# A change to a kernel

A Trainium2 kernel in Tile for eight cores. Each change is traced through the code before it is run; then its result is given, and at the end why.

## The inputs

From the reference program:

~~~python
D_MODEL = 1024
BATCH = 1
SEQ = 512
DEPTH = 1
D_MIX = D_MODEL
CONV_CH = D_MIX // 2
CONV_GROUPS = 8
CONV_K = 3
ATT_HEADS = 8
ATT_W = D_MIX - CONV_CH
HEAD_DIM = ATT_W // ATT_HEADS
Q_BLOCK = 128
PROJ_COLS = 3 * CONV_CH + 3 * ATT_W + ATT_HEADS
PEER_HEADS = 8
N_KEYS = 128
N_EXPERTS = N_KEYS * N_KEYS
PEER_TOPK = 16
D_KEY = 256
TOKEN_CHUNK = 128
EPS = 1e-6
kernel_name = "hymba_conv_fox_peer_adaln_block"
_drawn_inputs = setup_float32
def setup_float32(seed: int = 0) -> dict:
    key = jax.random.key(0)
    ks = jax.random.split(key, 17)
    nrm = jax.random.normal
    f32 = jnp.float32
    return {
        "x": nrm(ks[0], (BATCH, SEQ, D_MODEL), f32),
        "c": nrm(ks[1], (BATCH, D_MODEL), f32),
        "w_ada": nrm(ks[2], (DEPTH, D_MODEL, 6 * D_MODEL), f32) * (0.5 * D_MODEL ** -0.5),
        "b_ada": 0.01 * nrm(ks[3], (DEPTH, 6 * D_MODEL), f32),
        "norm1_g": 1.0 + 0.02 * nrm(ks[4], (DEPTH, D_MODEL), f32),
        "w_in": nrm(ks[5], (DEPTH, D_MODEL, PROJ_COLS), f32) * D_MODEL ** -0.5,
        "b_fgate": jax.random.uniform(ks[6], (DEPTH, ATT_HEADS), f32, 1.0, 4.0),
        "conv_w": nrm(ks[7], (DEPTH, CONV_K, CONV_CH), f32) * CONV_K ** -0.5,
        "q_norm_g": 1.0 + 0.02 * nrm(ks[8], (DEPTH, HEAD_DIM), f32),
        "k_norm_g": 1.0 + 0.02 * nrm(ks[9], (DEPTH, HEAD_DIM), f32),
        "w_out": nrm(ks[10], (DEPTH, D_MIX, D_MODEL), f32) * D_MIX ** -0.5,
        "norm2_g": 1.0 + 0.02 * nrm(ks[11], (DEPTH, D_MODEL), f32),
        "w_peer_q": nrm(ks[12], (DEPTH, D_MODEL, PEER_HEADS * D_KEY), f32) * D_MODEL ** -0.5,
        "sub_keys_1": nrm(ks[13], (DEPTH, N_KEYS, D_KEY // 2), f32) * (D_KEY // 2) ** -0.5,
        "sub_keys_2": nrm(ks[14], (DEPTH, N_KEYS, D_KEY // 2), f32) * (D_KEY // 2) ** -0.5,
        "expert_u": nrm(ks[15], (DEPTH, N_EXPERTS, D_MODEL), f32) * D_MODEL ** -0.5,
        "expert_v": nrm(ks[16], (DEPTH, N_EXPERTS, D_MODEL), f32) * 0.5,
    }
def setup_float32(seed=0):
    import zlib
    import numpy as np
    out = dict(_drawn_inputs(seed))
    spreads = {}
    factors = {'b_ada': 3.659,
     'norm1_g': 4.715,
     'q_norm_g': 64.0,
     'k_norm_g': 64.0,
     'norm2_g': 39.632,
     'b_fgate': 16.799}
    for name, (base, spread) in spreads.items():
        noise = np.random.default_rng([zlib.crc32(name.encode()), seed]).standard_normal(out[name].shape)
        drawn = base * np.exp(spread * noise) if base else spread * noise
        out[name] = __import__('jax').numpy.asarray(drawn.astype(out[name].dtype))
    for name, factor in factors.items():
        out[name] = (out[name] * factor).astype(out[name].dtype)
    return out
def setup_inputs():
    return {k: jnp.asarray(v).astype(jnp.bfloat16) for k, v in setup_float32(0).items()}
~~~

## The kernel

This version passes the check below. Parts that the changes do not touch are left out, as marked.

~~~python
from concourse import mybir
import concourse.bass as bass
F = mybir.dt.float32
B = mybir.dt.bfloat16
U = mybir.dt.uint16
A = mybir.AluOpType
ACT = mybir.ActivationFunctionType
AX = mybir.AxisListType
NS = mybir.DependencyClass.NoSync
SH = ("core_a", "core_b", "hbm")
NEG = -3.0e38
EPS = 1e-6
def input_shard_spec():
    return {
        "w_ada": (None, None, SH),
        "b_ada": (None, SH),
        "b_fgate": (None, SH),
        "conv_w": (None, None, SH),
        "expert_u": (None, SH, None),
        "expert_v": (None, SH, None),
    }
def kernel(tc, ins, outs):
    nc = tc.nc
    V, S, P, T, D = nc.vector, nc.scalar, nc.gpsimd, nc.tensor, nc.sync
# ... lines 25 to 27 left out
    with tc.sbuf_pool(name="sb", bufs=1) as sb:
# ... lines 29 to 33 left out
        def st(shape, dt, name, tag=None, bufs=None, pool=None):
            kw = {}
            if bufs:
                kw["bufs"] = bufs
            return (pool or cur[0]).tile(shape, dt, name=name, tag=tag or name, **kw)
        def pt(shape, dt, name, tag, bufs):
            return cps_[0].tile(shape, dt, name=name, tag=tag, bufs=bufs)
        def gate(dma, mm, cls=mybir.DependencyClass.Sync):
            tc.add_manual_dep(dma.ins, mm.ins.name,
                              mybir.DependencyInfo(cls, mybir.DependencyReason.DATA),
                              reason="issue order")
# ... lines 45 to 48 left out
        PARTS = [(0, 0, 16), (1, 0, 16), (2, 0, 16), (3, 0, 8), (3, 8, 8)]
        yr = [st([128, 8, 8 * n], B, f"yr{i}") for i, (g, t0, n) in enumerate(PARTS)]
        finr = [st([8 * n, 8, 128], B, f"finr{i}") for i, (g, t0, n) in enumerate(PARTS)]
        identf = st([128, 128], F, "identf")
        identb = st([128, 128], B, "identb")
        onesf = st([128, 128], F, "onesf")
        onesb = st([128, 128], B, "onesb")
        P.memset(onesf[:], 1.0)
        P.affine_select(out=identf[:], in_=onesf[:], compare_op=A.is_equal, fill=0.0, base=0,
                        pattern=[[-1, 128]], channel_multiplier=1)
        V.tensor_copy(identb[:], identf[:])
        V.memset(onesb[:], 1.0)
        early = st([128, 16384], B, "early", tag="big0")
        wada = early[:, 0:6144].rearrange("p (k c) -> p k c", c=768)
        whi = [early[:, 6144 + n : 6144 + n + 1544].rearrange("p (k c) -> p k c", c=193) for n in (0, 1544)]
        wlo = [early[:, 9232 + n : 9232 + n + 1544].rearrange("p (k c) -> p k c", c=193) for n in (0, 1544)]
        early_cm = tc.sbuf_pool(name="early", bufs=1)
        cur[0] = early_pool = early_cm.__enter__()
        cur[0] = sb
        win = [early[:, 12320 + 1544 * i : 12320 + 1544 * i + 8 * (193 - i)].rearrange("p (k c) -> p k c", k=8)
               for i in range(2)]
        xbig = st([128, 8192], B, "xbig", tag="eut0")
        xn = [xbig[:, 2048 * i : 2048 * i + 2048].rearrange("p (a d) -> p a d", a=2) for i in range(2)]
        xT = xbig[:, 4096:8192].rearrange("p (k t) -> p k t", t=512)
        vec = st([32, 128], B, "vec")
        n2v = st([8, 128], B, "n2v")
        S.dma_start(out=vec[0:8, :], in_=ins["c"][0, :].rearrange("(k p) -> k p", p=128))
        wada_v = ins["w_ada"][0, :, :].rearrange("(k p) c -> p k c", p=128)
        for q, eng in enumerate((D, S, D)):
            eng.dma_start(out=wada[:, :, 256 * q : 256 * q + 256], in_=wada_v[:, :, 256 * q : 256 * q + 256])
        P.dma_start(out=vec[16:22, :], in_=ins["b_ada"][0, :].rearrange("(k p) -> k p", p=128))
        P.dma_start(out=vec[8:16, :], in_=ins["norm1_g"][0, :].rearrange("(k p) -> k p", p=128))
# ... lines 81 to 85 left out
        wfg = st([128, 8], B, "wfg")
# ... lines 87 to 97 left out
        gq = st([64, 1], B, "gq")
        gk = st([64, 1], B, "gk")
        cw = st([64, 3], B, "cw")
        bfg = st([128, 1], B, "bfg")
        skn = st([128, 2, 128], B, "skn")
        P.dma_start(out=gq[:], in_=ins["q_norm_g"][0, :].rearrange("(p o) -> p o", o=1))
        P.dma_start(out=gk[:], in_=ins["k_norm_g"][0, :].rearrange("(p o) -> p o", o=1))
        P.dma_start(out=bfg[:], in_=ins["b_fgate"][:, :].to_broadcast([128, 1]))
        cmask = st([128, 128], B, "cmask")
        P.memset(cmask[:], 0.0)
        P.affine_select(out=cmask[:], in_=cmask[:], compare_op=A.is_ge, fill=-1.0e30, base=0,
                        pattern=[[-1, 128]], channel_multiplier=1)
        Ut = st([128, 128], F, "Ut")
        P.affine_select(out=Ut[:], in_=onesf[:], compare_op=A.is_ge, fill=0.0, base=0,
                        pattern=[[1, 128]], channel_multiplier=-1)
# ... lines 113 to 117 left out
        P.affine_select(out=bmask[:], in_=bmask[:], compare_op=A.is_ge, fill=0.0, base=0,
                        pattern=[[-16, 8], [0, 16]], channel_multiplier=1)
        P.affine_select(out=bmask[:], in_=bmask[:], compare_op=A.is_ge, fill=0.0, base=15,
                        pattern=[[16, 8], [0, 16]], channel_multiplier=-1)
        self_ = st([128, 16], F, "self_")
        selb = st([128, 16], B, "selb")
        cur[0] = early_pool
        qk = st([128, 4, 2, 65], F, "qk")
        gqk = st([65, 1], F, "gqk")
        V.memset(qk[:, :, 0, 64], 1.0)
        V.memset(gqk[64:65, :], 1.0)
        vf = st([128, 30], F, "vf", pool=sb)
        vps = pt([128, 8], B, "vps", "b", 1)
        T.transpose(vps[:], vec[0:8, :], identb[0:8, 0:8])
        V.tensor_copy(vf[:, 0:8], vps[:])
        sc32 = st([128, 8], F, "sc32")
        sce = st([128, 8], F, "sce")
# ... lines 135 to 153 left out
        imods = V.tensor_tensor(mods[:], mod0[:], mps[:, :, 1], A.add)
# ... lines 155 to 159 left out
        with coll as cc:
            cc.remote_dma_broadcast_einops(modall[:], mods[:], remote_sem=cc.sems[0], repeat="R p f -> S p R f")
            cc.wait_inc(cc.sems[0], 16, acquire=[modall[:]])
            mv = modall[:].rearrange("p r i -> p (r i)")
            sh1, sc1, g1 = mv[:, 0:8], mv[:, 8:16], mv[:, 16:24]
            sh2, scl2, g2 = mv[:, 24:32], mv[:, 32:40], mv[:, 40:48]
            ssx = st([128, 4], F, "ssx")
            xsq = st([128, 2, 1024], B, "xsq")
            for i in range(4):
                tp = pt([128, 8, 128], B, "xtp", "eu"[i % 2], 1)
                for kt in range(8):
                    xt = T.transpose(tp[:, kt, :], xn[i // 2][:, i % 2, kt * 128 : kt * 128 + 128], identb[:])
                    gate(xt, imp, NS)
                if i % 2 == 0:
                    S.activation(xT[:, :, i * 128 : i * 128 + 128], tp[:], ACT.Copy)
                else:
                    gate(V.tensor_copy(xT[:, :, i * 128 : i * 128 + 128], tp[:]), imods, NS)
            def rsqrt_small(dst, src, mean, nm, newton, after=None):
                a = st(list(src.shape), F, nm + "a")
                r0 = st(list(src.shape), F, nm + "r")
                t0 = st(list(src.shape), F, nm + "t")
                first = V.tensor_scalar(a[:], src, mean, EPS, A.mult, A.add)
                if after is not None:
                    gate(first, after, NS)
                S.activation(r0[:], a[:], ACT.Ln)
                if not newton:
                    return S.activation(dst, r0[:], ACT.Exp, scale=-0.5)
                S.activation(r0[:], r0[:], ACT.Exp, scale=-0.5)
                V.tensor_tensor(t0[:], r0[:], r0[:], A.mult)
                V.tensor_tensor(t0[:], t0[:], a[:], A.mult)
                V.tensor_scalar(t0[:], t0[:], -0.5, 1.5, A.mult, A.add)
                V.tensor_tensor(dst, t0[:], r0[:], A.mult)
            A1 = st([128, 8], F, "A1")
            A2 = st([128, 8], F, "A2", pool=sb)
            ia1 = V.scalar_tensor_tensor(A1[:], sc1, 1.0, vf[:, 8:16], A.add, A.mult)
            eun = st([128, 16, 1024], B, "eun", tag="big1", pool=sb)
            eu_v = ins["expert_u"][0, :, :].rearrange("(k p) d -> p k d", p=128)
# ... lines 197 to 200 left out
            D.dma_start(out=wout[64:128, :, :], in_=ins["w_out"][0, 512:1024, :].rearrange("(s p) d -> p s d", p=64))
            gate(P.dma_start(out=cw[:], in_=ins["conv_w"][0, :, :].rearrange("k p -> p k")), ia1)
            gate(P.dma_start(out=n2v[:], in_=ins["norm2_g"][0, :].rearrange("(k p) -> k p", p=128)), ia1)
            gate(P.dma_start(out=skn[:, 0, :], in_=ins["sub_keys_1"][0, :, :]), ia1)
            gate(P.dma_start(out=skn[:, 1, :], in_=ins["sub_keys_2"][0, :, :]), ia1)
            sh1b = st([128, 8, 2], B, "sh1b")
            V.tensor_copy(sh1b[:, :, 0], sh1)
            ilo = V.tensor_tensor(sh1b[:, :, 1], sh1, sh1b[:, :, 0], A.subtract)
            NC = (193, 192)
            def fold(w):
                for kt in range(8):
                    last = S.activation(whi[w][:, kt, 0 : NC[w]], win[w][:, kt, :], ACT.Copy, scale=A1[:, kt : kt + 1])
                    V.scalar_tensor_tensor(wlo[w][:, kt, 0 : NC[w]], win[w][:, kt, :], A1[:, kt : kt + 1],
                                           whi[w][:, kt, 0 : NC[w]], A.mult, A.subtract)
                return last
            def project(pp, w, kts):
                for kt in kts:
                    for wt in (whi, wlo):
                        for i in range(4):
                            T.matmul(pp[i // 2][:, i % 2, :], lhsT=xT[:, kt, i * 128 : i * 128 + 128],
                                     rhs=wt[w][:, kt, 0 : NC[w]],
                                     start=(kt == 0 and wt is whi and i % 2 == 0), stop=(kt == 7 and wt is wlo),
                                     skip_group_check=True)
            def shift(w, tag):
                a = pt([128, 193], F, "shps", tag, 1)
                for kt in range(8):
                    T.matmul(a[0:2, 0 : NC[w]], lhsT=sh1b[:, kt, :], rhs=win[w][:, kt, :], start=(kt == 0), stop=(kt == 7))
                b = st([2, 193], F, f"shw2{w}")
                if w:
                    S.activation(b[:, 0 : NC[w]], a[0:2, 0 : NC[w]], ACT.Copy)
                else:
                    V.tensor_copy(b[:, 0 : NC[w]], a[0:2, 0 : NC[w]])
                yield
                d = pt([128, 193], F, "shpb", tag, 1)
                T.matmul(d[:, 0 : NC[w]], lhsT=onesf[0:2, :], rhs=b[:, 0 : NC[w]], start=True, stop=True)
                e = st([128, 193], F, f"shw{w}")
                S.activation(e[:, 0 : NC[w]], d[:, 0 : NC[w]], ACT.Copy)
                yield e
            def eu_transpose(et, tag, nb, dve, after=None):
                tpe = pt([128, 8, 128], B, "tpe", tag, nb)
                for kt in range(8):
                    T.transpose(tpe[:, kt, :], eun[:, et, kt * 128 : kt * 128 + 128], identb[:])
                dst = euT[et // 8][:, et % 8, :, :]
                ie = V.tensor_copy(dst, tpe[:]) if dve else S.activation(dst, tpe[:], ACT.Copy)
                if after is not None:
                    gate(ie, after, NS)
            euT = [None, st([128, 8, 8, 128], B, "euT1", pool=sb, tag="eut1")]
            V.tensor_copy(win[0][:, :, 192], wfg[:])
            ppa = [pt([128, 2, 193], F, f"ppa{i}", "a", 2) for i in range(2)]
            ppb = [pt([128, 2, 192], F, f"ppb{i}", "d", 2) for i in range(2)]
            ifold = fold(0)
            for i in range(4):
                x_i = xn[i // 2][:, i % 2, :]
                if i % 2 == 0:
                    gate(S.activation(xsq[:, i % 2, :], x_i, ACT.Square, accum_out=ssx[:, i : i + 1]), ifold, NS)
                else:
                    gate(V.scalar_tensor_tensor(xsq[:, i % 2, :], x_i, 1.0, x_i, A.mult, A.mult,
                                                accum_out=ssx[:, i : i + 1]), ilo, NS)
            rinv = st([128, 4], F, "rinv")
            rsqrt_small(rinv[:], ssx[:], 1.0 / 1024, "rx", True, after=ilo)
            fold(1)
            spm_cm.__exit__(None, None, None)
            order = tc.manual_schedule(engines={mybir.EngineType.SP, mybir.EngineType.PE})
            order.__enter__()
            project(ppa, 0, range(3))
            sha, shb = shift(0, "c"), shift(1, "e")
            next(sha)
            project(ppa, 0, range(3, 5))
            next(shb)
            project(ppa, 0, range(5, 6))
            shwa = next(sha)
            project(ppa, 0, range(6, 7))
            shwb = next(shb)
            project(ppa, 0, range(7, 8))
            Pa = st([128, 4, 193], F, "Pa")
            Pc = st([128, 4, 192], F, "Pc")
            for i in range(4):
                V.scalar_tensor_tensor(Pa[:, i, :], ppa[i // 2][:, i % 2, :], rinv[:, i : i + 1], shwa[:], A.mult, A.add)
            project(ppb, 1, range(3))
            n2p = pt([128, 8], B, "n2p", "u", 1)
            T.transpose(n2p[:], n2v[:], identb[0:8, 0:8])
            project(ppb, 1, range(3, 4))
            hp = tc.high_priority(offset=260)
            hp.__enter__()
            qsq = st([128, 4, 2, 64], F, "qsq")
            qkv_v = Pa[:, :, 0:128].rearrange("p i (w d) -> p i w d", w=2)
            qss = st([128, 8], F, "qss")
            V.tensor_tensor(qsq[:], qkv_v, qkv_v, A.mult)
            V.tensor_reduce(qss[:], qsq[:].rearrange("p i w d -> p (i w) d"), AX.X, A.add)
            zf = st([128, 4], F, "zf")
            lf = st([128, 4], F, "lf")
            V.tensor_tensor(zf[:], Pa[:, :, 192], bfg[:].to_broadcast([128, 4]), A.add)
            V.scalar_tensor_tensor(lf[:], zf[:], -1.0, zf[:], A.mult, A.min)
            S.activation(lf[:], lf[:], ACT.Exp)
            S.activation(lf[:], lf[:], ACT.Ln, bias=1.0)
            qr = st([128, 8], F, "qr")
            rsqrt_small(qr[:], qss[:], 1.0 / 64, "rq", True)
            V.scalar_tensor_tensor(lf[:], zf[:], 0.0, lf[:], A.min, A.subtract)
            V.tensor_tensor(qk[:, :, :, 0:64], qkv_v,
                            qr[:].rearrange("p (i w) -> p i w", w=2).unsqueeze(3).to_broadcast([128, 4, 2, 64]), A.mult)
            fps = pt([128, 4], F, "fps", "c", 1)
            T.matmul(fps[:], lhsT=Ut[:], rhs=lf[:], start=True, stop=False)
            for n in (3, 2, 1):
                T.matmul(fps[:, 4 - n : 4], lhsT=onesf[:], rhs=lf[:, 0:n], start=False, stop=(n == 1))
            S.activation(qk[:, :, 1, 64], fps[:], ACT.Copy, scale=-1.0)
            project(ppb, 1, range(4, 5))
            qT = st([128, 512], F, "qT")
            kT = st([128, 512], F, "kT")
            gkf = st([64, 1], F, "gkf")
            P.tensor_scalar(gkf[:], gk[:], 0.125, None, A.mult)
            P.tensor_tensor(gqk[0:64, :], gq[:], gkf[:], A.mult)
            qps = pt([128, 512], F, "qps", "b", 1)
            for i in range(4):
                T.transpose(qps[0:65, 128 * i : 128 * i + 128], qk[:, i, 0, :], identf[:])
            V.tensor_scalar(qT[0:65, :], qps[0:65, :], gqk[:, 0:1], None, A.mult)
            kps = pt([128, 512], F, "kps", "c", 1)
            for i in range(4):
                T.transpose(kps[0:65, 128 * i : 128 * i + 128], qk[:, i, 1, :], identf[:])
            S.activation(kT[0:65, :], kps[0:65, :], ACT.Copy)
            vb = st([128, 4, 64], B, "vb")
            S.activation(vb[:], Pa[:, :, 128:192], ACT.Copy)
            project(ppb, 1, range(5, 6))
            pT = st([128, 4, 512], B, "pT")
            ysend = st([128, 8, 64], B, "ysend")
            s3 = pt([128, 512], F, "sps3", "a", 2)
            s20 = pt([128, 512], F, "sps2", "a", 2)
            s1 = pt([128, 256], F, "sps1", "e", 1)
            sps = [s20[:, 384:512], s1[:], s20[:, 0:384], s3[:]]
            pbs = {}
            def scores(i):
                n = 128 * (i + 1)
                T.matmul(sps[i], lhsT=qT[0:65, 128 * i : 128 * i + 128], rhs=kT[0:65, 0:n], start=True, stop=False,
                         skip_group_check=True)
                T.matmul(sps[i][:, n - 128 : n], lhsT=identb[:], rhs=cmask[:], start=False, stop=True,
                         skip_group_check=True)
            def softmax(i):
                n = 128 * (i + 1)
                nm = st([128, 1], F, "nm", bufs=2)
                V.tensor_reduce(nm[:], sps[i], AX.X, A.max, negate=True)
                pe = st([128, 512], F, "pe", bufs=2)
                zz = st([128, 1], F, "zz", bufs=2)
                S.activation(pe[:, 0:n], sps[i], ACT.Exp, bias=nm[:, 0:1], accum_out=zz[:])
                V.reciprocal(zz[:], zz[:])
                pb = st([128, 512], B, "pb", bufs=2)
                V.tensor_scalar(pb[:, 0:n], pe[:, 0:n], zz[:, 0:1], None, A.mult)
                pbs[i] = pb
            def probs_t(i):
                tp = pt([128, 4, 128], B, "tp", "b", 1)
                for j in range(i + 1):
                    T.transpose(tp[:, j, :], pbs[i][:, 128 * j : 128 * j + 128], identb[:])
                S.activation(pT[:, 0 : i + 1, 128 * i : 128 * i + 128], tp[:, 0 : i + 1, :], ACT.Copy)
            def values(i):
                for j in range(i + 1):
                    T.matmul(psY[64:128, 128 * i : 128 * i + 128], lhsT=vb[:, j, :],
                             rhs=pT[:, j, 128 * i : 128 * i + 128], start=(j == 0), stop=(j == i))
                yv = psY[64:128, 128 * i : 128 * i + 128].rearrange("p (r t) -> p r t", t=64)
                V.tensor_copy(ysend[64:128, 2 * i : 2 * i + 2, :], yv)
            for i in (3, 2, 0):
                scores(i)
            softmax(3)
            softmax(2)
            project(ppb, 1, range(6, 7))
            scores(1)
            softmax(1)
            softmax(0)
            probs_t(3)
            project(ppb, 1, range(7, 8))
            psY = pt([128, 512], F, "psY", "c", 1)
            for i in range(4):
                V.scalar_tensor_tensor(Pc[:, i, :], ppb[i // 2][:, i % 2, :], rinv[:, i : i + 1], shwb[:, 0:192], A.mult, A.add)
            zc = st([128, 4, 64], F, "zc")
            P.tensor_tensor(zc[:], Pc[:, :, 64:128], Pc[:, :, 128:192], A.mult)
            values(3)
            probs_t(2)
            hp.__exit__(None, None, None)
            eu_transpose(15, "u", 1, True)
            values(2)
            probs_t(1)
            eu_transpose(14, "d", 2, False)
            values(1)
            probs_t(0)
            zps = pt([128, 512], F, "zps", "e", 1)
            for i in range(4):
                T.transpose(zps[0:64, 128 * i : 128 * i + 128], zc[:, i, :], identf[:])
            values(0)
            cps = pt([128, 512], F, "cps", "d", 2)
            for i in range(4):
                T.transpose(cps[0:64, 128 * i : 128 * i + 128], Pc[:, i, 0:64], identf[:])
            cwf = st([64, 3], F, "cwf")
            P.tensor_copy(cwf[:], cw[:])
            za = st([64, 512], F, "za")
            with tc.high_priority(offset=200):
                S.activation(za[:], zps[0:64, :], ACT.Copy, scale=cwf[:, 2:3])
                V.scalar_tensor_tensor(za[:, 1:512], zps[0:64, 0:511], cwf[:, 1:2], za[:, 1:512], A.mult, A.add)
                V.scalar_tensor_tensor(za[:, 2:512], zps[0:64, 0:510], cwf[:, 0:1], za[:, 2:512], A.mult, A.add)
                V.tensor_tensor(ysend[0:64, :, :].rearrange("p r t -> p (r t)"), za[:], cps[0:64, :], A.mult)
            cc.remote_dma_broadcast_einops(
                yrecv[:].rearrange("p r c -> p (r c)"), ysend[:].rearrange("p r t -> p (r t)"),
                remote_sem=cc.sems[1], rearrange="R p (S c) -> S p (R c)")
            cc.wait_inc(cc.sems[1], 16, acquire=[yrecv[:]])
# ... lines 401 to 410 left out
            V.tensor_copy(skT[:], skp[:])
            eu_transpose(11, "d", 2, False)
            eu_transpose(10, "d", 2, True)
            V.tensor_reduce(self_[:], identf[:].rearrange("p (h t) -> p t h", t=16), AX.X, A.add)
            V.tensor_copy(selb[:], self_[:])
            V.tensor_copy(vf[:, 22:30], n2p[:])
            V.scalar_tensor_tensor(A2[:], scl2, 1.0, vf[:, 22:30], A.add, A.mult)
            wq = st([128, 8, 2048], B, "wq", pool=sb, tag="big0")
            wq_v = ins["w_peer_q"][0, :, :].rearrange("(k p) c -> p k c", p=128)
# ... lines 420 to 436 left out
            eu2 = {}
            def eu_early(et, tag, nb):
                tpe = pt([128, 8, 128], B, "tpe", tag, nb)
                for kt in range(8):
                    T.transpose(tpe[:, kt, :], eun[:, et, kt * 128 : kt * 128 + 128], identb[:])
                eu2[et] = tpe
            def eu_evac(et, eng, after):
                dst = euT[et // 8][:, et % 8, :, :]
                gate(V.tensor_copy(dst, eu2[et][:]) if eng is V else S.activation(dst, eu2[et][:], ACT.Copy), after, NS)
# ... lines 446 to 482 left out
            for b in range(2):
# ... lines 484 to 489 left out
                for hf in range(2):
# ... lines 491 to 494 left out
                    else:
                        S.activation(dst, src, ACT.Copy)
            def all_scores():
                for g in range(4):
                    for hf in range(2):
                        T.matmul(psS[g // 2][:, g % 2, hf, :], lhsT=qf[:, hf, g, :, :], rhs=skT[:, hf, :], start=True, stop=True)
# ... lines 501 to 504 left out
            for q in range(8):
                gate(D.dma_start(out=ev[:, 2 * q : 2 * q + 2, :], in_=ev_v[:, 2 * q : 2 * q + 2, :]), iev)
            def expert_up(et):
                psA = pt([128, 8, 64], F, "psA", *(("c", 1) if et % 3 == 0 else ("a", 2)))
                for kt in range(8):
                    T.matmul(psA[:], lhsT=euT[et // 8][:, et % 8, kt, :], rhs=h2all[:, :, kt, :], start=(kt == 0), stop=(kt == 7))
                    if kt % 4 == 3:
                        yield
                S.activation(gl[:, et, :].rearrange("p (r t) -> p r t", t=64), psA[:], ACT.Gelu)
            Gs = st([128, 4, 8, 16, 16], B, "Gs", pool=sb, tag="wout")
            m3s, ohs = {}, {}
            def topk_scores(g):
                sc = psS[g // 2][:, g % 2, :, :]
                vv = st([128, 2, 16], F, "vv", bufs=2)
# ... lines 519 to 570 left out
                m3s[g] = m3
            def topk_onehot(g):
                m3 = m3s[g]
                psI = pt([128, 3, 16], F, "psI", "b", 1)
# ... lines 575 to 588 left out
                ohs[g] = (oh1, oh2)
            def topk_scatter(g):
                oh1, oh2 = ohs[g]
                for q in range(4):
# ... lines 593 to 604 left out
            ags = {}
            def gate_experts(i):
                g, t0, n = PARTS[i]
                ag = st([128, 16, 8, n], B, "ag", bufs=2)
                a = 16 * g + t0
                glv = gl.rearrange("p e (r t) -> p e r t", t=64)[:, :, :, a : a + n]
                grv = Gr[g][:].rearrange("p r e t -> p e r t")[:, :, :, t0 : t0 + n]
                nq = 4 if i == 0 else 2
                for q in range(nq):
                    es = slice(16 // nq * q, 16 // nq * (q + 1))
                    with tc.high_priority(offset=600):
                        last = V.tensor_tensor(ag[:, es, :, :], glv[:, es, :, :], grv[:, es, :, :], A.mult)
                ags[i] = ag, last
            def expert_down(i):
                g, t0, n = PARTS[i]
                ag = ags[i][0]
# ... lines 621 to 637 left out
                cc.wait_inc(cc.sems[7 + i], 16, acquire=[yr[i][:]])
            def finish(i, after=None):
                g, t0, n = PARTS[i]
                a = 16 * g + t0
# ... lines 642 to 658 left out
                D.dma_start(out=dst, in_=finr[i][:])
            def run(main, *side):
                side = list(side)
                for _ in main:
                    if side and next(side[0], self_) is self_:
                        side.pop(0)
                for f in side:
                    for _ in f:
                        pass
            def chain(*gens):
                for f in gens:
                    yield from f
# ... lines 671 to 699 left out
            run(dn[1], wait(4), topk_scatter(3))
            run(dn[2], wait(2), finish(0, after=2))
            gate_experts(3)
            run(dn[3], wait(2), finish(1, after=3))
            gate_experts(4)
            run(dn[4], wait(2), finish(2, after=4))
            run(finish(3))
            run(finish(4))
# ... lines 708 to 711 left out
~~~

## The check

Each version is built for the chip and then run in the instruction-level simulator with its race detector on. The run must end, and the outputs must be finite and agree with the reference within bounds. A version can fail by a data race, a semaphore race, a deadlock, NaN or inf, wrong values, a read of memory that it has not written, or a refusal by the build. The simulator fills memory that was never written with NaN and refuses most reads of bytes that still belong to an earlier tile. Tile gives a tile its slot at its first write; tiles of one tag take their slots in the order in which the code first writes them, while other ready work may be reordered; a deadlock over slots is found when the kernel is built.

## Change 1, to the kernel above

~~~diff
--- before.py
+++ after.py
@@ -67,6 +67,7 @@
         cur[0] = sb
         win = [early[:, 12320 + 1544 * i : 12320 + 1544 * i + 8 * (193 - i)].rearrange("p (k c) -> p k c", k=8)
                for i in range(2)]
+        wst = early[:, 6144:12320].rearrange("p (h w k c) -> p w k h c", h=2, w=2, c=193)
         xbig = st([128, 8192], B, "xbig", tag="eut0")
         xn = [xbig[:, 2048 * i : 2048 * i + 2048].rearrange("p (a d) -> p a d", a=2) for i in range(2)]
         xT = xbig[:, 4096:8192].rearrange("p (k t) -> p k t", t=512)
@@ -122,10 +123,23 @@
         self_ = st([128, 16], F, "self_")
         selb = st([128, 16], B, "selb")
         cur[0] = early_pool
-        qk = st([128, 4, 2, 65], F, "qk")
-        gqk = st([65, 1], F, "gqk")
-        V.memset(qk[:, :, 0, 64], 1.0)
-        V.memset(gqk[64:65, :], 1.0)
+        qT = st([128, 512], F, "qT")
+        kT = st([128, 512], F, "kT")
+        V.memset(qT[64:68, :], 1.0)
+        blk = st([128, 128], B, "blk")
+        P.memset(blk[:], 0.0)
+        P.memset(blk[0:64, 0:64], 1.0)
+        P.memset(blk[64:128, 64:128], 1.0)
+        nsel = st([128, 4], F, "nsel")
+        P.memset(nsel[:], -1.0)
+        P.affine_select(out=nsel[:], in_=nsel[:], compare_op=A.is_equal, fill=0.0, base=-64,
+                        pattern=[[-1, 4]], channel_multiplier=1)
+        rsel = st([8, 2, 128], B, "rsel")
+        P.memset(rsel[:], 1.0)
+        P.affine_select(out=rsel[:], in_=rsel[:], compare_op=A.is_ge, fill=0.0, base=-4,
+                        pattern=[[-2, 2], [0, 128]], channel_multiplier=1)
+        P.affine_select(out=rsel[:], in_=rsel[:], compare_op=A.is_ge, fill=0.0, base=5,
+                        pattern=[[2, 2], [0, 128]], channel_multiplier=-1)
         vf = st([128, 30], F, "vf", pool=sb)
         vps = pt([128, 8], B, "vps", "b", 1)
         T.transpose(vps[:], vec[0:8, :], identb[0:8, 0:8])
@@ -166,14 +180,17 @@
             ssx = st([128, 4], F, "ssx")
             xsq = st([128, 2, 1024], B, "xsq")
             for i in range(4):
+                x_i = xn[i // 2][:, i % 2, :]
+                if i == 0:
+                    V.scalar_tensor_tensor(xsq[:, 0, :], x_i, 1.0, x_i, A.mult, A.mult, accum_out=ssx[:, i : i + 1])
+                else:
+                    S.activation(xsq[:, 1, :], x_i, ACT.Square, accum_out=ssx[:, i : i + 1])
+            for i in range(4):
                 tp = pt([128, 8, 128], B, "xtp", "eu"[i % 2], 1)
                 for kt in range(8):
                     xt = T.transpose(tp[:, kt, :], xn[i // 2][:, i % 2, kt * 128 : kt * 128 + 128], identb[:])
                     gate(xt, imp, NS)
-                if i % 2 == 0:
-                    S.activation(xT[:, :, i * 128 : i * 128 + 128], tp[:], ACT.Copy)
-                else:
-                    gate(V.tensor_copy(xT[:, :, i * 128 : i * 128 + 128], tp[:]), imods, NS)
+                V.tensor_copy(xT[:, :, i * 128 : i * 128 + 128], tp[:])
             def rsqrt_small(dst, src, mean, nm, newton, after=None):
                 a = st(list(src.shape), F, nm + "a")
                 r0 = st(list(src.shape), F, nm + "r")
@@ -189,6 +206,7 @@
                 V.tensor_tensor(t0[:], t0[:], a[:], A.mult)
                 V.tensor_scalar(t0[:], t0[:], -0.5, 1.5, A.mult, A.add)
                 V.tensor_tensor(dst, t0[:], r0[:], A.mult)
+                return a
             A1 = st([128, 8], F, "A1")
             A2 = st([128, 8], F, "A2", pool=sb)
             ia1 = V.scalar_tensor_tensor(A1[:], sc1, 1.0, vf[:, 8:16], A.add, A.mult)
@@ -203,9 +221,25 @@
             gate(P.dma_start(out=n2v[:], in_=ins["norm2_g"][0, :].rearrange("(k p) -> k p", p=128)), ia1)
             gate(P.dma_start(out=skn[:, 0, :], in_=ins["sub_keys_1"][0, :, :]), ia1)
             gate(P.dma_start(out=skn[:, 1, :], in_=ins["sub_keys_2"][0, :, :]), ia1)
-            sh1b = st([128, 8, 2], B, "sh1b")
-            V.tensor_copy(sh1b[:, :, 0], sh1)
-            ilo = V.tensor_tensor(sh1b[:, :, 1], sh1, sh1b[:, :, 0], A.subtract)
+            sh1b = st([128, 8, 8], B, "sh1b")
+            P.memset(sh1b[:], 0.0)
+            sh1w = sh1b[:, :, 0:4].rearrange("p k (a b) -> p k a b", b=2)
+            sh1c = sh1.unsqueeze(2).to_broadcast([128, 8, 2])
+            V.tensor_copy(sh1w[:, :, :, 0], sh1c)
+            ilo = V.tensor_tensor(sh1w[:, :, :, 1], sh1c, sh1w[:, :, :, 0], A.subtract)
+            rinv = st([128, 4], F, "rinv")
+            va = rsqrt_small(rinv[:], ssx[:], 1.0 / 1024, "rx", True)
+            rowc = st([128, 4, 4], F, "rowc")
+            rowb = st([128, 4, 8], B, "rowb")
+            V.tensor_tensor(rowc[:, :, 0], va[:], rinv[:], A.mult)
+            V.tensor_copy(rowc[:, :, 1], rowc[:, :, 0])
+            V.tensor_scalar(rowc[:, :, 2], va[:], 64.0 * EPS, None, A.mult)
+            V.tensor_copy(rowc[:, :, 3], rinv[:])
+            V.tensor_copy(rowb[:, :, 0:2], rowc[:, :, 0:2])
+            V.tensor_tensor(rowb[:, :, 2:4], rowc[:, :, 0:2], rowb[:, :, 0:2], A.subtract)
+            rb2 = rowb[:, :, 4:8].rearrange("p i (a b) -> p i a b", b=2)
+            V.tensor_copy(rb2[:, :, :, 0], rowc[:, :, 2:4])
+            V.tensor_tensor(rb2[:, :, :, 1], rowc[:, :, 2:4], rb2[:, :, :, 0], A.subtract)
             NC = (193, 192)
             def fold(w):
                 for kt in range(8):
@@ -213,29 +247,29 @@
                     V.scalar_tensor_tensor(wlo[w][:, kt, 0 : NC[w]], win[w][:, kt, :], A1[:, kt : kt + 1],
                                            whi[w][:, kt, 0 : NC[w]], A.mult, A.subtract)
                 return last
-            def project(pp, w, kts):
+            def proj_qk(kts):
                 for kt in kts:
-                    for wt in (whi, wlo):
+                    for h in range(2):
+                        T.matmul(psQK[:], lhsT=wst[:, 0, kt, h, 0:128], rhs=xT[:, kt, :],
+                                 start=(kt == 0 and h == 0), stop=False, skip_group_check=True)
                         for i in range(4):
-                            T.matmul(pp[i // 2][:, i % 2, :], lhsT=xT[:, kt, i * 128 : i * 128 + 128],
-                                     rhs=wt[w][:, kt, 0 : NC[w]],
-                                     start=(kt == 0 and wt is whi and i % 2 == 0), stop=(kt == 7 and wt is wlo),
-                                     skip_group_check=True)
+                            T.matmul(psVF[:, i, :], lhsT=xT[:, kt, i * 128 : i * 128 + 128],
+                                     rhs=wst[:, 0, kt, h, 128:193],
+                                     start=(kt == 0 and h == 0 and i == 0), stop=False, skip_group_check=True)
+            def proj_conv(kts):
+                for kt in kts:
+                    for h in range(2):
+                        T.matmul(psZ[:], lhsT=wst[:, 1, kt, h, 64:192], rhs=xT[:, kt, :],
+                                 start=(kt == 0 and h == 0), stop=False)
+                    T.matmul(psC[:], lhsT=wst[:, 1, kt, :, 0:64], rhs=xT[:, kt, :], start=(kt == 0), stop=False)
             def shift(w, tag):
                 a = pt([128, 193], F, "shps", tag, 1)
                 for kt in range(8):
-                    T.matmul(a[0:2, 0 : NC[w]], lhsT=sh1b[:, kt, :], rhs=win[w][:, kt, :], start=(kt == 0), stop=(kt == 7))
-                b = st([2, 193], F, f"shw2{w}")
-                if w:
-                    S.activation(b[:, 0 : NC[w]], a[0:2, 0 : NC[w]], ACT.Copy)
-                else:
-                    V.tensor_copy(b[:, 0 : NC[w]], a[0:2, 0 : NC[w]])
-                yield
-                d = pt([128, 193], F, "shpb", tag, 1)
-                T.matmul(d[:, 0 : NC[w]], lhsT=onesf[0:2, :], rhs=b[:, 0 : NC[w]], start=True, stop=True)
-                e = st([128, 193], F, f"shw{w}")
-                S.activation(e[:, 0 : NC[w]], d[:, 0 : NC[w]], ACT.Copy)
-                yield e
+                    T.matmul(a[0:8, 0 : NC[w]], lhsT=sh1b[:, kt, :], rhs=win[w][:, kt, :], start=(kt == 0), stop=(kt == 7))
+                b = st([8, 2, 193], B, f"shw{w}")
+                S.activation(b[:, 0, 0 : NC[w]], a[0:8, 0 : NC[w]], ACT.Copy)
+                V.tensor_tensor(b[:, 1, 0 : NC[w]], a[0:8, 0 : NC[w]], b[:, 0, 0 : NC[w]], A.subtract)
+                return b
             def eu_transpose(et, tag, nb, dve, after=None):
                 tpe = pt([128, 8, 128], B, "tpe", tag, nb)
                 for kt in range(8):
@@ -245,81 +279,78 @@
                 if after is not None:
                     gate(ie, after, NS)
             euT = [None, st([128, 8, 8, 128], B, "euT1", pool=sb, tag="eut1")]
-            V.tensor_copy(win[0][:, :, 192], wfg[:])
-            ppa = [pt([128, 2, 193], F, f"ppa{i}", "a", 2) for i in range(2)]
-            ppb = [pt([128, 2, 192], F, f"ppb{i}", "d", 2) for i in range(2)]
-            ifold = fold(0)
-            for i in range(4):
-                x_i = xn[i // 2][:, i % 2, :]
-                if i % 2 == 0:
-                    gate(S.activation(xsq[:, i % 2, :], x_i, ACT.Square, accum_out=ssx[:, i : i + 1]), ifold, NS)
-                else:
-                    gate(V.scalar_tensor_tensor(xsq[:, i % 2, :], x_i, 1.0, x_i, A.mult, A.mult,
-                                                accum_out=ssx[:, i : i + 1]), ilo, NS)
-            rinv = st([128, 4], F, "rinv")
-            rsqrt_small(rinv[:], ssx[:], 1.0 / 1024, "rx", True, after=ilo)
+            P.tensor_copy(win[0][:, :, 192], wfg[:])
+            psQK = pt([128, 512], F, "psQK", "a", 2)
+            psVF = pt([128, 4, 65], F, "psVF", "a", 2)
+            psZ = pt([128, 512], F, "psZ", "d", 2)
+            psC = pt([128, 512], F, "psC", "d", 2)
+            fold(0)
             fold(1)
             spm_cm.__exit__(None, None, None)
             order = tc.manual_schedule(engines={mybir.EngineType.SP, mybir.EngineType.PE})
             order.__enter__()
-            project(ppa, 0, range(3))
-            sha, shb = shift(0, "c"), shift(1, "e")
-            next(sha)
-            project(ppa, 0, range(3, 5))
-            next(shb)
-            project(ppa, 0, range(5, 6))
-            shwa = next(sha)
-            project(ppa, 0, range(6, 7))
-            shwb = next(shb)
-            project(ppa, 0, range(7, 8))
-            Pa = st([128, 4, 193], F, "Pa")
-            Pc = st([128, 4, 192], F, "Pc")
+            proj_qk(range(3))
+            rps = pt([8, 512], F, "rps", "b", 1)
             for i in range(4):
-                V.scalar_tensor_tensor(Pa[:, i, :], ppa[i // 2][:, i % 2, :], rinv[:, i : i + 1], shwa[:], A.mult, A.add)
-            project(ppb, 1, range(3))
-            n2p = pt([128, 8], B, "n2p", "u", 1)
-            T.transpose(n2p[:], n2v[:], identb[0:8, 0:8])
-            project(ppb, 1, range(3, 4))
+                T.matmul(rps[:, 128 * i : 128 * i + 128], lhsT=rowb[:, i, :], rhs=identb[:], start=True, stop=True)
+            rowv = st([8, 512], B, "rowv")
+            S.activation(rowv[:], rps[:], ACT.Copy)
+            proj_qk(range(3, 5))
+            shw0 = shift(0, "c")
+            proj_qk(range(5, 7))
+            shw1 = shift(1, "e")
+            proj_qk(range(7, 8))
+            for h in range(2):
+                T.matmul(psQK[:], lhsT=shw0[:, h, 0:128], rhs=rowv[:], start=False, stop=(h == 1), skip_group_check=True)
+            for h in range(2):
+                for i in range(4):
+                    T.matmul(psVF[:, i, :], lhsT=rowv[:, 128 * i : 128 * i + 128], rhs=shw0[:, h, 128:193],
+                             start=False, stop=(h == 1), skip_group_check=True)
             hp = tc.high_priority(offset=260)
             hp.__enter__()
-            qsq = st([128, 4, 2, 64], F, "qsq")
-            qkv_v = Pa[:, :, 0:128].rearrange("p i (w d) -> p i w d", w=2)
-            qss = st([128, 8], F, "qss")
-            V.tensor_tensor(qsq[:], qkv_v, qkv_v, A.mult)
-            V.tensor_reduce(qss[:], qsq[:].rearrange("p i w d -> p (i w) d"), AX.X, A.add)
+            psN = pt([128, 512], F, "psN", "u", 1)
+            qsq = st([128, 512], B, "qsq")
+            rq = st([128, 512], F, "rq")
+            gkf = st([64, 1], F, "gkf")
+            gqk = st([64, 1], F, "gqk")
+            P.tensor_scalar(gkf[:], gk[:], 0.125, None, A.mult)
+            P.tensor_tensor(gqk[:], gq[:], gkf[:], A.mult)
+            T.matmul(psN[:], lhsT=rsel[:, 0, :], rhs=rowv[:], start=True, stop=False, skip_group_check=True)
+            HV = [slice(0, 256), slice(256, 512)]
+            for hv in HV:
+                S.activation(qsq[:, hv], psQK[:, hv], ACT.Square)
             zf = st([128, 4], F, "zf")
-            lf = st([128, 4], F, "lf")
-            V.tensor_tensor(zf[:], Pa[:, :, 192], bfg[:].to_broadcast([128, 4]), A.add)
-            V.scalar_tensor_tensor(lf[:], zf[:], -1.0, zf[:], A.mult, A.min)
-            S.activation(lf[:], lf[:], ACT.Exp)
-            S.activation(lf[:], lf[:], ACT.Ln, bias=1.0)
-            qr = st([128, 8], F, "qr")
-            rsqrt_small(qr[:], qss[:], 1.0 / 64, "rq", True)
-            V.scalar_tensor_tensor(lf[:], zf[:], 0.0, lf[:], A.min, A.subtract)
-            V.tensor_tensor(qk[:, :, :, 0:64], qkv_v,
-                            qr[:].rearrange("p (i w) -> p i w", w=2).unsqueeze(3).to_broadcast([128, 4, 2, 64]), A.mult)
-            fps = pt([128, 4], F, "fps", "c", 1)
-            T.matmul(fps[:], lhsT=Ut[:], rhs=lf[:], start=True, stop=False)
-            for n in (3, 2, 1):
-                T.matmul(fps[:, 4 - n : 4], lhsT=onesf[:], rhs=lf[:, 0:n], start=False, stop=(n == 1))
-            S.activation(qk[:, :, 1, 64], fps[:], ACT.Copy, scale=-1.0)
-            project(ppb, 1, range(4, 5))
-            qT = st([128, 512], F, "qT")
-            kT = st([128, 512], F, "kT")
-            gkf = st([64, 1], F, "gkf")
-            P.tensor_scalar(gkf[:], gk[:], 0.125, None, A.mult)
-            P.tensor_tensor(gqk[0:64, :], gq[:], gkf[:], A.mult)
-            qps = pt([128, 512], F, "qps", "b", 1)
-            for i in range(4):
-                T.transpose(qps[0:65, 128 * i : 128 * i + 128], qk[:, i, 0, :], identf[:])
-            V.tensor_scalar(qT[0:65, :], qps[0:65, :], gqk[:, 0:1], None, A.mult)
-            kps = pt([128, 512], F, "kps", "c", 1)
-            for i in range(4):
-                T.transpose(kps[0:65, 128 * i : 128 * i + 128], qk[:, i, 1, :], identf[:])
-            S.activation(kT[0:65, :], kps[0:65, :], ACT.Copy)
+            lf = st([128, 4, 2], F, "lf")
+            l0 = lf[:, :, 0]
+            V.tensor_tensor(zf[:], psVF[:, :, 64], rinv[:], A.mult)
+            V.tensor_tensor(zf[:], zf[:], bfg[:].to_broadcast([128, 4]), A.add)
+            V.scalar_tensor_tensor(l0, zf[:], -1.0, zf[:], A.mult, A.min)
             vb = st([128, 4, 64], B, "vb")
-            S.activation(vb[:], Pa[:, :, 128:192], ACT.Copy)
-            project(ppb, 1, range(5, 6))
+            V.tensor_tensor(vb[:], psVF[:, :, 0:64], rinv[:].unsqueeze(2).to_broadcast([128, 4, 64]), A.mult)
+            proj_conv(range(1))
+            for hv in HV:
+                T.matmul(psN[:, hv], lhsT=blk[:], rhs=qsq[:, hv], start=False, stop=True, skip_group_check=True)
+            for q, hv in enumerate(HV):
+                S.activation(rq[:, hv], psN[:, hv], ACT.Ln, scale=1.0 / 64)
+                S.activation(rq[:, hv], rq[:, hv], ACT.Exp, scale=-0.5)
+                if q == 0:
+                    S.activation(l0, l0, ACT.Exp)
+                    S.activation(l0, l0, ACT.Ln, bias=1.0)
+                V.tensor_tensor(kT[0:64, hv], psQK[64:128, hv], rq[64:128, hv], A.mult)
+                V.scalar_tensor_tensor(qT[0:64, hv], psQK[0:64, hv], gqk[:, 0:1], rq[0:64, hv], A.mult, A.mult)
+                if q == 0:
+                    V.scalar_tensor_tensor(l0, zf[:], 0.0, l0, A.min, A.subtract)
+                    V.memset(lf[:, 0, 1], 0.0)
+                    for b in range(3):
+                        V.tensor_tensor(lf[:, b + 1, 1], lf[:, b, 1], lf[:, b, 0], A.add)
+            proj_conv(range(1, 2))
+            psW = pt([128, 128], F, "psW", "c", 1)
+            T.matmul(psW[64:68, :], lhsT=lf[:, :, 0], rhs=Ut[:], start=True, stop=False)
+            T.matmul(psW[64:68, :], lhsT=lf[:, :, 1], rhs=onesf[:], start=False, stop=True)
+            V.tensor_tensor(kT[64:68, :].rearrange("p (b t) -> p b t", t=128),
+                            psW[64:68, :].unsqueeze(1).to_broadcast([4, 4, 128]),
+                            nsel[64:68, :].unsqueeze(2).to_broadcast([4, 4, 128]), A.mult)
+            proj_conv(range(2, 3))
             pT = st([128, 4, 512], B, "pT")
             ysend = st([128, 8, 64], B, "ysend")
             s3 = pt([128, 512], F, "sps3", "a", 2)
@@ -329,7 +360,7 @@
             pbs = {}
             def scores(i):
                 n = 128 * (i + 1)
-                T.matmul(sps[i], lhsT=qT[0:65, 128 * i : 128 * i + 128], rhs=kT[0:65, 0:n], start=True, stop=False,
+                T.matmul(sps[i], lhsT=qT[0:68, 128 * i : 128 * i + 128], rhs=kT[0:68, 0:n], start=True, stop=False,
                          skip_group_check=True)
                 T.matmul(sps[i][:, n - 128 : n], lhsT=identb[:], rhs=cmask[:], start=False, stop=True,
                          skip_group_check=True)
@@ -359,41 +390,52 @@
                 scores(i)
             softmax(3)
             softmax(2)
-            project(ppb, 1, range(6, 7))
+            proj_conv(range(3, 4))
             scores(1)
             softmax(1)
             softmax(0)
+            proj_conv(range(4, 5))
+            rT = pt([128, 512], F, "rT", "u", 1)
+            T.matmul(rT[:], lhsT=rsel[:, 1, :], rhs=rowv[:], start=True, stop=True)
+            rinvT = st([128, 512], F, "rinvT")
+            S.activation(rinvT[:], rT[:], ACT.Copy)
             probs_t(3)
-            project(ppb, 1, range(7, 8))
+            proj_conv(range(5, 7))
             psY = pt([128, 512], F, "psY", "c", 1)
-            for i in range(4):
-                V.scalar_tensor_tensor(Pc[:, i, :], ppb[i // 2][:, i % 2, :], rinv[:, i : i + 1], shwb[:, 0:192], A.mult, A.add)
-            zc = st([128, 4, 64], F, "zc")
-            P.tensor_tensor(zc[:], Pc[:, :, 64:128], Pc[:, :, 128:192], A.mult)
             values(3)
             probs_t(2)
+            proj_conv(range(7, 8))
+            for h in range(2):
+                T.matmul(psZ[:], lhsT=shw1[:, h, 64:192], rhs=rowv[:], start=False, stop=(h == 1))
+            T.matmul(psC[:], lhsT=shw1[:, :, 0:64], rhs=rowv[:], start=False, stop=True)
+            values(2)
+            probs_t(1)
+            cwf = st([64, 3], F, "cwf")
+            P.tensor_copy(cwf[:], cw[:])
+            z0 = st([64, 512], F, "z0")
+            z1 = st([64, 512], F, "z1")
+            c0 = st([64, 512], F, "c0")
+            c1 = st([64, 512], F, "c1")
+            za = st([64, 512], F, "za")
+            V.tensor_tensor(z0[:], psZ[0:64, :], rinvT[0:64, :], A.mult)
+            V.tensor_tensor(z1[:], psZ[64:128, :], rinvT[64:128, :], A.mult)
+            P.tensor_tensor(z0[:], z0[:], z1[:], A.mult)
+            V.tensor_tensor(c0[:], psC[0:64, :], rinvT[0:64, :], A.mult)
+            V.tensor_tensor(c1[:], psC[64:128, :], rinvT[64:128, :], A.mult)
+            P.tensor_tensor(c0[:], c0[:], c1[:], A.add)
+            S.activation(za[:], z0[:], ACT.Copy, scale=cwf[:, 2:3])
+            V.scalar_tensor_tensor(za[:, 1:512], z0[:, 0:511], cwf[:, 1:2], za[:, 1:512], A.mult, A.add)
+            V.scalar_tensor_tensor(za[:, 2:512], z0[:, 0:510], cwf[:, 0:1], za[:, 2:512], A.mult, A.add)
+            P.tensor_tensor(ysend[0:64, :, :].rearrange("p r t -> p (r t)"), za[:], c0[:], A.mult)
+            values(1)
+            probs_t(0)
+            values(0)
             hp.__exit__(None, None, None)
             eu_transpose(15, "u", 1, True)
-            values(2)
-            probs_t(1)
+            n2p = pt([128, 8], B, "n2p", "e", 1)
+            T.transpose(n2p[:], n2v[:], identb[0:8, 0:8])
+            V.tensor_copy(vf[:, 22:30], n2p[:])
             eu_transpose(14, "d", 2, False)
-            values(1)
-            probs_t(0)
-            zps = pt([128, 512], F, "zps", "e", 1)
-            for i in range(4):
-                T.transpose(zps[0:64, 128 * i : 128 * i + 128], zc[:, i, :], identf[:])
-            values(0)
-            cps = pt([128, 512], F, "cps", "d", 2)
-            for i in range(4):
-                T.transpose(cps[0:64, 128 * i : 128 * i + 128], Pc[:, i, 0:64], identf[:])
-            cwf = st([64, 3], F, "cwf")
-            P.tensor_copy(cwf[:], cw[:])
-            za = st([64, 512], F, "za")
-            with tc.high_priority(offset=200):
-                S.activation(za[:], zps[0:64, :], ACT.Copy, scale=cwf[:, 2:3])
-                V.scalar_tensor_tensor(za[:, 1:512], zps[0:64, 0:511], cwf[:, 1:2], za[:, 1:512], A.mult, A.add)
-                V.scalar_tensor_tensor(za[:, 2:512], zps[0:64, 0:510], cwf[:, 0:1], za[:, 2:512], A.mult, A.add)
-                V.tensor_tensor(ysend[0:64, :, :].rearrange("p r t -> p (r t)"), za[:], cps[0:64, :], A.mult)
             cc.remote_dma_broadcast_einops(
                 yrecv[:].rearrange("p r c -> p (r c)"), ysend[:].rearrange("p r t -> p (r t)"),
                 remote_sem=cc.sems[1], rearrange="R p (S c) -> S p (R c)")
@@ -413,7 +455,6 @@
             eu_transpose(10, "d", 2, True)
             V.tensor_reduce(self_[:], identf[:].rearrange("p (h t) -> p t h", t=16), AX.X, A.add)
             V.tensor_copy(selb[:], self_[:])
-            V.tensor_copy(vf[:, 22:30], n2p[:])
             V.scalar_tensor_tensor(A2[:], scl2, 1.0, vf[:, 22:30], A.add, A.mult)
             wq = st([128, 8, 2048], B, "wq", pool=sb, tag="big0")
             wq_v = ins["w_peer_q"][0, :, :].rearrange("(k p) c -> p k c", p=128)
~~~

### Trace

1. Hunks in order.
 - `wst` is a view over `early[:, 6144:12320]`.
 - `qk` and the old `gqk` go. `qT`/`kT` move up. `blk`, `nsel` and `rsel` are new.
 - The squares of x move ahead of the `xtp` transposes, and all four `xT` copies go to VectorE.
 - `rsqrt_small` returns `a`.
 - `sh1b` widens to 8 columns. `rowc` and `rowb` are new.
 - `project` becomes `proj_qk` and `proj_conv`, and `shift` becomes one call.
 - PSUM: `psQK`,`psVF` on "a"; `psZ`,`psC` on "d"; `rps` on "b"; `psN`,`rT` on "u"; `psW` on "c"; `n2p` moves to "e".
 - Norms, gate cumsum and conv become channel-major. `scores` uses K=68.
 - The late `vf[:, 22:30]` copy moves up.

2. Does `wst` name the bytes that `fold` writes? The width is 2·2·8·193 = 6176 = 12320−6144. In order (h w k c), h=0,w=0 is 6144 and h=0,w=1 is 7688, which are `whi`. h=1 gives 9232 and 10776, which are `wlo`. Both views are of the tile `early`, so the dependency is seen. Column 192 of w=1 is never written; reads there are `64:192` and `0:64` only. Closed.

3. Is the shift term algebraically right? `sh1w` columns 0..3 are s_hi, s_lo, s_hi, s_lo; 4..7 are zero by `P.memset(sh1b[:], 0.0)`. `rowb` columns are r_hi, r_hi, r_lo, r_lo, then eps hi/lo, then rinv hi/lo, with r = a·rinv = sqrt(a). The K=8 product is (s_hi+s_lo)(r_hi+r_lo). Scaling by rinv later leaves exactly s. `shw` keeps hi and lo of the fp32 result, and both h are multiplied. The lines agree.

4. `rsel`: the first select keeps p ≥ 4+2j, the second p ≤ 5+2j. j=0 takes rows 4,5 (64·EPS·a), j=1 rows 6,7 (rinv). `psN` is therefore 64·EPS·a plus the sum of squares, and `scale=1.0/64` gives mean(u²)+EPS·a. Since the true q is rinv·u, this is the same normalisation.

5. PSUM accumulation. `psVF` is 4·65·4 = 1040 bytes, one bank. Only kt=0,h=0,i=0 has start; i=1..3 find cleared bits and overwrite, as the Trainium skill's PSUM page says of groups with disjoint columns. At kt=7 h=1 all add, then the `shw0` rows add. `psN`: start over all 512 columns, then two halves added with start=False. `psW[64:68]`: one group of two matmuls. `rps`: four finished starts at disjoint columns; later starts clear bits, not data. `psC`: lhsT is [128,2,64], so rows 0..63 hold hi and 64..127 lo; `shw1[:, :, 0:64]` matches, and `c0 + c1` joins them. Nothing is lost.

6. Gate term. `lf[:, b, 1]` for b=0 is 0, b=1 is lf0, b=3 is lf0+lf1+lf2. Ut gives the within-block cumsum and `onesf` the earlier total. `nsel` keeps −1 where p = 64+j, so `kT[64+b]` holds −F in block b and zeros elsewhere. `V.memset(qT[64:68, :], 1.0)` covers all four contraction rows. Scores receive −F of the key, as before.

7. Are slots freed in PE order?
 - "a": `psQK`, `psVF`, then `s3`, `s20`. The `kT` and `qT` products that read `psQK` need `psN`, issued earlier; readers of `psVF` need `rinv`.
 - "b": `rps`, read into `rowv`, then `tp`.
 - "c": `shps`, `psW`, `psY`; `psW` is read before `kT` is complete, so before scores.
 - "e": `shps`, `s1`, `n2p`; `s1` is freed by `softmax(1)`.
 - "u": `psN`, `rT`, tpe 15; `rT` is freed by the `rinvT` copy.
 - "d": `psZ`, `psC`, then tpe 14; their readers need `rinvT`, whose matmul precedes them on PE.
 Each release depends only on earlier PE work, so no cycle appears.

8. Bank conflicts: `psQK` is read by ScalarE and VectorE, `psN` is written in halves and read by ScalarE. These are dependencies within one tile, and Tile serialises same-bank engine pairs. The removed gates on `imods`, `ilo` and `ifold` were NoSync order hints; no data wait goes with them.

9. Operand legality. Each new VectorE op has at most one PSUM input: `kT` takes `psQK[64:128]` with `rq[64:128]` in SBUF, z and c use `rinvT`. GpSimd ops (`z0*z1`, `c0+c1`, `ysend`) touch SBUF only, both inputs at partition 0. `psW` starts at 64, an allowed column tile. Output at 0 from inputs at 64: the VectorE page tracks input and output start quadrants separately, which speaks for its being allowed. `lf[:, 0, 1]` is a one-dimensional access pattern; the Trainium skill does not say whether a builder pads it, so no finding rests on it.

10. Conv: `z0`·`z1` equals the former `zc`. Taps use `cwf` 2, 1, 0 with shifts 0, 1, 2 as before, now reading SBUF instead of PSUM. `n2p` is copied to `vf[:, 22:30]` before `A2`. `vb` and `zf` multiply `psVF` by `rinv`. All written first.

11. Space: added z0, z1, c0, c1, rinvT and rq are 12288 bytes, rowv 1024, small tiles under 1 KiB. Removed are qk 2080, Pa 3088, Pc 3072, zc 1024, half of qsq 1024 and about 1544 of shift tiles. Growth is some 2 KiB. The total cannot be formed from the printed lines.

12. Precision: `qsq` is now bf16 where it was fp32, and the Newton step on the q/k norm is gone. Does that matter with gains of 64? Scores have spread about 64·64/8·8 = 4096. Rounding each of 64 squares by about 0.0016 gives about 3.5e-4 on the sum, 1.7e-4 on the norm. A query's factor only changes its row's sharpness; a key's factor shifts a top score near 12000 by about 2. Typical top gaps are near 1000, so about 4096·5/1170 ≈ 17 of the 4096 head rows sit near enough a tie to change. The rest keep the same nearly one-hot choice. Downstream already rounds `ysend` and `pb` to bf16. The projections and row vectors keep their hi/lo pairs. The bounds are not printed, so this remains a risk, not a certain failure.

13. Left out or partly left out (`expert_down`, `finish`, `topk_onehot`, `topk_scatter`, `topk_scores`): their lines are not guessed at.

14. Weighing: no race, slot cycle, unwritten read or illegal operand was found. The riskiest new access is the K=68 score matmul, closed by `V.memset(qT[64:68, :], 1.0)` and the full write of `kT[64:68, :]`. The remaining doubt is wrong values from the bf16 squares, touching few rows; after it, a refusal over the one-dimensional pattern or space. The forecast is a pass, with moderate confidence.

Verdict before the run: it passes the check (chance of passing: 63 in 100).

### Result

The version was refused by the build.

~~~text
AssertionError: matmul: the stationary operand (lhsT) lowers to [[16384, 128], [3088, 2], [1, 64]], which must be a [K, M] pattern with exactly one free dimension (got 3 dims including the partition dim); slice or rearrange lhsT so its free dims merge (the compiler back end: "RHS AP can only have one free dimension")
~~~

## Trying a fix

The refused operand is the stationary side of the `psC` matmul in `proj_conv`, `lhsT=wst[:, 1, kt, :, 0:64]`. In `wst` one step of `h` is 2·8·193 = 3088 elements, so taking both halves with 64 columns gives the message's `[3088, 2], [1, 64]` behind the partition pair `[16384, 128]`. The step 3088 is not 64, so the dims cannot merge, while `lhsT` may have one free dimension. Slicing the last dim of `shw1[:, :, 0:64]` leaves the same slip, `[193, 2], [1, 64]`. A repair can pass one `h` at a time, as the `psZ` matmuls do. Adding both halves into `psC[0:64]` keeps one accumulation group in the bank and forms in PSUM the sum that `c0 + c1` formed afterwards, so `c1` and its add must go: rows 64 to 127 are then unwritten.

~~~diff
--- before.py
+++ after.py
@@ -262,5 +262,6 @@
                         T.matmul(psZ[:], lhsT=wst[:, 1, kt, h, 64:192], rhs=xT[:, kt, :],
                                  start=(kt == 0 and h == 0), stop=False)
-                    T.matmul(psC[:], lhsT=wst[:, 1, kt, :, 0:64], rhs=xT[:, kt, :], start=(kt == 0), stop=False)
+                        T.matmul(psC[0:64, :], lhsT=wst[:, 1, kt, h, 0:64], rhs=xT[:, kt, :],
+                                 start=(kt == 0 and h == 0), stop=False)
             def shift(w, tag):
                 a = pt([128, 193], F, "shps", tag, 1)
@@ -408,5 +409,5 @@
             for h in range(2):
                 T.matmul(psZ[:], lhsT=shw1[:, h, 64:192], rhs=rowv[:], start=False, stop=(h == 1))
-            T.matmul(psC[:], lhsT=shw1[:, :, 0:64], rhs=rowv[:], start=False, stop=True)
+                T.matmul(psC[0:64, :], lhsT=shw1[:, h, 0:64], rhs=rowv[:], start=False, stop=(h == 1))
             values(2)
             probs_t(1)
@@ -416,5 +417,4 @@
             z1 = st([64, 512], F, "z1")
             c0 = st([64, 512], F, "c0")
-            c1 = st([64, 512], F, "c1")
             za = st([64, 512], F, "za")
             V.tensor_tensor(z0[:], psZ[0:64, :], rinvT[0:64, :], A.mult)
@@ -422,6 +422,4 @@
             P.tensor_tensor(z0[:], z0[:], z1[:], A.mult)
             V.tensor_tensor(c0[:], psC[0:64, :], rinvT[0:64, :], A.mult)
-            V.tensor_tensor(c1[:], psC[64:128, :], rinvT[64:128, :], A.mult)
-            P.tensor_tensor(c0[:], c0[:], c1[:], A.add)
             S.activation(za[:], z0[:], ACT.Copy, scale=cwf[:, 2:3])
             V.scalar_tensor_tensor(za[:, 1:512], z0[:, 0:511], cwf[:, 1:2], za[:, 1:512], A.mult, A.add)
~~~

Every printed `lhsT` of the change now has one free dimension; `lf[:, :, 0]` is the strided pattern `[2, 4]`. `psC` has one start at `kt == 0`, `h == 0`, 17 further adds less the start's own place in the 18, and one stop. Space falls by 2048 bytes per partition with `c1`. The build stopped early, so later lines such as `V.memset(lf[:, 0, 1], 0.0)`, the slot order and the bf16 squares are untested. A pass is somewhat more likely than not. Chance of passing: 57 in 100.

The patched version was refused by the build.

~~~text
AssertionError: ap=AP(tensor=SBTensorHandle(name='lf_533', shape=VecI64([128, 4, 2]), dtype=dt.float32, base_partition=0, manual_sbuf_range=None, manual_base_name=None, donated_from=None), offset=1, ap=[[8, 128]], const_val=None, runtime_checks=(), dep_tracking_offset=None)
ant_traceback:   File "test.py", line 543, in test_kernel
_ret = kernel(tc, ins, outs)
File "kernel.py", line 344, in kernel
V.memset(lf[:, 0, 1], 0.0)
I-552: DVE Memset out=[sym_ap(lf_533)] mode=Const constant=0  update:S[DVE_88]+=3 layer=timed_kernel
~~~

### A second try, on top of the first

The first fault is gone: the build now gets past the first `proj_conv` call, and a second fault that it hid shows. The message prints `V.memset(lf[:, 0, 1], 0.0)` with `offset=1` and `ap=[[8, 128]]`. `lf` is `[128, 4, 2]`, so a partition row holds 4·2 = 8 elements. Two integer indices remove both free dims and leave the partition pair alone; the assertion rejects that pattern, likely for want of a free dimension. The change set this off with the memset, and its loop repeats it in `lf[:, b + 1, 1]`, `lf[:, b, 1]` and `lf[:, b, 0]`. A repair has to keep one free dim of count 1: a slice of the block index does so and names the same bytes. The other printed accesses of the change keep a free dim.

~~~diff
--- before.py
+++ after.py
@@ -342,7 +342,7 @@
                 if q == 0:
                     V.scalar_tensor_tensor(l0, zf[:], 0.0, l0, A.min, A.subtract)
-                    V.memset(lf[:, 0, 1], 0.0)
+                    V.memset(lf[:, 0:1, 1], 0.0)
                     for b in range(3):
-                        V.tensor_tensor(lf[:, b + 1, 1], lf[:, b, 1], lf[:, b, 0], A.add)
+                        V.tensor_tensor(lf[:, b + 1 : b + 2, 1], lf[:, b : b + 1, 1], lf[:, b : b + 1, 0], A.add)
             proj_conv(range(1, 2))
             psW = pt([128, 128], F, "psW", "c", 1)
~~~

The memset and the three adds now carry `[partition, 1]` patterns over the same elements, so the message cannot recur there and the prefix sums are unchanged. No tile, byte or instruction is added. What the check has not yet settled stays open: the `psW[64:68, :]` matmuls, the broadcast write of `kT[64:68, :]`, and the values with bf16 squares. The risk of a further fault is real, but a pass is more likely. Chance of passing: 62 in 100.

The patched version passed the check.

The run passed, so the two patches together cure both faults for the check; it was not run on a chip. No run tested the `shw1` edit alone. The first patch gives up the packing of hi and lo over 128 rows of `psC`: 18 matmuls replace 9, in exchange for dropping `c1`, its multiply and its add. The second gives up nothing. In the first forecast, "17 further adds less the start's own place in the 18" means one start and 17 adds. The printed lines show no other place to mend.

## Why change 1 failed

The build decides both cases. By its first message, a matmul's stationary operand must be a [K, M] pattern with exactly one free dimension. The old `project` kept within this: its `lhsT` was a 128-column run of `xT`, and the weights were the moving operand. The second refusal prints only the memset's pattern and no rule. As the same elements pass once a free dimension of count 1 is kept beside the partition pair, its lack was the fault; the adds in the loop were mended in the same patch, and no run tested their old form. The old `lf` was `[128, 4]` and was always sliced.

On a chip. The build refuses this version, so no program exists and nothing reaches a chip.

The trace in hindsight. Step 5 went wrong. It says "lhsT is [128,2,64], so rows 0..63 hold hi and 64..127 lo; `shw1[:, :, 0:64]` matches". The mapping of rows is right, but the step took for granted that a stationary operand may have two free dims that do not merge. Step 9, on operand legality, checked VectorE, GpSimd and the `psW` start, and never the lowered shape of any `lhsT`. Step 14 rests on that gap: it reports no illegal operand and names the K=68 score matmul as the riskiest new access.

The `rearrange` of `wst` already showed the gap between its two halves. The first message does not hold the moving operand to this rule, and `rhs=h2all[:, :, kt, :]` stands in the passing kernel.

Step 9 also noticed that `lf[:, 0, 1]` has no free dimension left, but rested no finding on it. The second run shows that this was a fault of its own, hidden behind the first. Step 12's worry about the bf16 `qsq` did not come true: the patched version keeps those squares and its outputs are within the bounds.

To carry over. When a change makes a multi-dimensional slice the `lhsT` of a matmul without a DoubleRow `perf_mode`, write out its [step, count] pairs: the free dims must merge into one. They do not merge when both dims have more than one entry and the outer dim's step is not the inner count times the inner step. Where integer indices would remove every free dim of an access, keep one as a slice of length 1.
